# A change to a kernel

A Trainium2 kernel in raw Bass. Each change is traced through the code before it is run; then its result is given, and at the end why.

## The inputs

From the reference program:

~~~python
D_MODEL = 1024
BATCH = 1
SEQ = 256
DEPTH = 2
HEAD_DIM = 64
EPS = 1e-6
A_HEADS = 4
A_PATTERNS = ((128, 1), (512, 4), (2048, 16))
A_BLOCK = 128
ROPE_THETA = 500000.0
ROPE_DIM = HEAD_DIM // 4
R_HEADS = 4
R_QK_DIM = 64
R_V_DIM = 128
R_CHUNK = 128
R_ROPE_THETA = 10000.0
S_CHANNELS = 256
S_GROUP = 16
S_GROUPS = S_CHANNELS // S_GROUP
S_STATE = 64
A_WIDTH = A_HEADS * HEAD_DIM
R_WIDTH = R_HEADS * R_V_DIM
MIX_WIDTH = A_WIDTH + R_WIDTH + S_CHANNELS
IN_SPLITS = (A_WIDTH, A_WIDTH, A_WIDTH, R_HEADS * R_QK_DIM, R_HEADS * R_QK_DIM, R_WIDTH, R_WIDTH, S_CHANNELS)
IN_COLS = sum(IN_SPLITS)
D_FF = 2816
N_EXPERTS = 8
TOP_K = 2
D_FF_EXPERT = 3584
kernel_name = "hybrid_dilated_retention_s5_moe_block"
_drawn_inputs = setup_inputs
def setup_inputs(seed: int = 0) -> dict:
    key = jax.random.key(seed)
    ks = iter(jax.random.split(key, 32))
    f32 = jnp.float32
    L = DEPTH
    NE = (DEPTH + 1) // 2
    NO = DEPTH // 2
    G, P = S_GROUPS, S_STATE
    def nrm(shape, scale):
        return jax.random.normal(next(ks), shape, f32) * scale
    return {
        "x": nrm((BATCH, SEQ, D_MODEL), 1.0),
        "norm1_g": 1.0 + nrm((L, D_MODEL), 0.02),
        "w_in": nrm((L, D_MODEL, IN_COLS), D_MODEL ** -0.5),
        "q_norm_g": 1.0 + nrm((L, HEAD_DIM), 0.02),
        "k_norm_g": 1.0 + nrm((L, HEAD_DIM), 0.02),
        "ret_gn_g": 1.0 + nrm((L, R_WIDTH), 0.02),
        "ssm_a_re": -0.5 + nrm((L, G, P), 0.01),
        "ssm_a_im": jnp.pi * jnp.arange(P, dtype=f32)[None, None, :] + nrm((L, G, P), 0.01),
        "ssm_b_re": nrm((L, G, P, S_GROUP), (2 * S_GROUP) ** -0.5),
        "ssm_b_im": nrm((L, G, P, S_GROUP), (2 * S_GROUP) ** -0.5),
        "ssm_c_re": nrm((L, G, S_GROUP, P), 0.5),
        "ssm_c_im": nrm((L, G, S_GROUP, P), 0.5),
        "ssm_d": nrm((L, S_CHANNELS), 0.5),
        "ssm_log_dt": jax.random.uniform(next(ks), (L, G), f32, math.log(1e-3), math.log(1e-1)),
        "ssm_glu_w": nrm((L, S_CHANNELS, S_CHANNELS), S_CHANNELS ** -0.5),
        "ssm_glu_b": nrm((L, S_CHANNELS), 0.01),
        "w_out": nrm((L, MIX_WIDTH, D_MODEL), MIX_WIDTH ** -0.5),
        "norm2_g": 1.0 + nrm((L, D_MODEL), 0.02),
        "ffn_w_gate": nrm((NE, D_MODEL, D_FF), D_MODEL ** -0.5),
        "ffn_w_up": nrm((NE, D_MODEL, D_FF), D_MODEL ** -0.5),
        "ffn_w_down": nrm((NE, D_FF, D_MODEL), D_FF ** -0.5),
        "moe_router": nrm((NO, D_MODEL, N_EXPERTS), D_MODEL ** -0.5),
        "moe_w_gate": nrm((NO, N_EXPERTS, D_MODEL, D_FF_EXPERT), D_MODEL ** -0.5),
        "moe_w_up": nrm((NO, N_EXPERTS, D_MODEL, D_FF_EXPERT), D_MODEL ** -0.5),
        "moe_w_down": nrm((NO, N_EXPERTS, D_FF_EXPERT, D_MODEL), D_FF_EXPERT ** -0.5),
    }
def setup_inputs(seed=0):
    import zlib
    import numpy as np
    out = dict(_drawn_inputs(seed))
    spreads = {}
    factors = {'q_norm_g': 8.0, 'k_norm_g': 8.0, 'ssm_a_re': 39.228, 'ssm_glu_b': 22.123}
    for name, (base, spread) in spreads.items():
        noise = np.random.default_rng([zlib.crc32(name.encode()), seed]).standard_normal(out[name].shape)
        drawn = base * np.exp(spread * noise) if base else spread * noise
        out[name] = jnp.asarray(drawn.astype(out[name].dtype))
    for name, factor in factors.items():
        out[name] = (out[name] * factor).astype(out[name].dtype)
    return out
~~~

## The kernel

This version passes the check below. Parts that the changes do not touch are left out, as marked.

~~~python
from contextlib import ExitStack
import numpy as np
# ... lines 3 to 8 stand in the diff
AX_X = mybir.AxisListType.X
P = 128
SEQ, D = 256, 1024
NT = SEQ // P
KC = D // P
HD = 64
HEADS = 4
RV = 128
GROUPS, GC, STATES = 16, 16, 64
CH = 8
NCH = SEQ // CH
EPS = 1e-6
BLK = 512
PROJ = 2304
NE = 8
# ... lines 24 to 31 left out
NCONST = _at
# ... lines 33 to 39 left out
NPAR = _at
def constants():
# ... lines 42 to 53 left out
    for nm, theta, rot in (("A", 500000.0, 16), ("R", 10000.0, 64)):
        half = rot // 2
# ... lines 56 to 68 left out
    put("decay", np.stack([np.concatenate([dT[h, 0:P, :], dT[h, P:, P:]], 1) for h in range(HEADS)], 1))
    put("sg", np.stack([np.where(p < 64, -1, 1), np.where(p < 64, 1, -1)], 1))
    put("rev", np.tile(np.arange(NE, 0, -1), (P, 1)))
# ... lines 72 to 79 left out
    return mixer(0), mixer(1)
def trunk(nc, a, out):
    x, w_in, w_out = a["x"], a["w_in"], a["w_out"]
    w_gate, w_up, w_down = a["ffn_w_gate"], a["ffn_w_up"], a["ffn_w_down"]
    m_gate, m_up, m_down = a["moe_w_gate"], a["moe_w_up"], a["moe_w_down"]
    FU = w_gate.shape[2] // 256
    MU = m_gate.shape[3] // BLK
# ... lines 87 to 94 stand in the diff
    BASE = [0, MIX + FFN_TILES]
    gu_at = lambda u: MIX + 2 if u == 0 else MIX + 3 * u + 1
    d_at = lambda u: MIX + 3 * u + (5 if u < FU - 1 else 3)
    mgu_at = lambda u: 4 if u == 0 else 6 * u + 2
    md_at = lambda u: 6 * u + (10 if u < MU - 1 else 6)
    with ExitStack() as ctx:
        def sem(name):
            return ctx.enter_context(nc.semaphore(name))
# ... lines 103 to 187 stand in the diff
            v = cst[:, o:o + n]
            if len(shape) > 1:
                names = "abcd"[:len(shape)]
                v = v.rearrange(f"p ({' '.join(names)}) -> p {' '.join(names)}",
                                **{k: s for k, s in zip(names, shape)})
            return v
        def R(l, name, *shape):
            o, n = PO[name]
            v = par[:, l, o:o + n]
            if len(shape) > 1:
                names = "abcd"[:len(shape)]
                v = v.rearrange(f"p ({' '.join(names)}) -> p {' '.join(names)}",
                                **{k: s for k, s in zip(names, shape)})
            return v
        ident = C("ident")
        x_in, cst_in, par_in, router_in = sem("x_in"), sem("cst_in"), sem("par_in"), sem("router_in")
        tile_in = [sem(f"tile_in{s}") for s in range(RA)]
        tile_used = sem("tile_used")
        mtile_in = [sem(f"mtile_in{s}") for s in range(RM)]
        mtile_used = sem("mtile_used")
        ss_ready, rstd_ready, xs_ready = sem("ss_ready"), sem("rstd_ready"), sem("xs_ready")
        nT_ps, xnT_ready = sem("nT_ps"), sem("xnT_ready")
        proj_ready, u_ready = sem("proj_ready"), sem("u_ready")
        u_out, u_in = sem("u_out"), sem("u_in")
        sincos_arg, trig_ready, poles_ready, prep_ready = (
            sem("sincos_arg"), sem("trig_ready"), sem("poles_ready"), sem("prep_ready"))
        prepT_ps, prepT_ev, K_raw, K_ready, toep_in = (
            sem("prepT_ps"), sem("prepT_ev"), sem("K_raw"), sem("K_ready"), sem("toep_in"))
        x_ps, x_sb, scan_ready, hs_ready, y_ps = (
            sem("x_ps"), sem("x_sb"), sem("scan_ready"), sem("hs_ready"), sem("y_ps"))
        perm_ps, gelu_ready, y_out, z_in = sem("perm_ps"), sem("gelu_ready"), sem("y_out"), sem("z_in")
        glu_ps, sgm_ready, mixS_ready = sem("glu_ps"), sem("sgm_ready"), sem("mixS_ready")
        sq_ready, ssq_ready, rq_ready = sem("sq_ready"), sem("ssq_ready"), sem("rq_ready")
        qk_ready, qr_ready, qkT_ps, qkT_ready = sem("qk_ready"), sem("qr_ready"), sem("qkT_ps"), sem("qkT_ready")
        s_ps, s_masked, negm_ready, exp_ready, p_ready = (
            sem("s_ps"), sem("s_masked"), sem("negm_ready"), sem("exp_ready"), sem("p_ready"))
        pT_ps, PT_ready, att_ps = sem("pT_ps"), sem("PT_ready"), sem("att_ps")
        rs_ps, AT_ready, ry_ps = sem("rs_ps"), sem("AT_ready"), sem("ry_ps")
        var_ready, rvar_ready, mixed_ready = sem("var_ready"), sem("rvar_ready"), sem("mixed_ready")
        mT_ps, mixT_ready, h1_ready = sem("mT_ps"), sem("mixT_ready"), sem("h1_ready")
        sil_ready, hT_ready, h2_ready = sem("sil_ready"), sem("hT_ready"), sem("h2_ready")
        lg_ps, lgm_ready, lge_ready, mask_ready, pos_ps, hot_ready, flag_ready = (
# ... lines 230 to 238 stand in the diff
        block = ctx.enter_context(nc.Block())
        class Steps:
            def __init__(self, eng, s):
                self.eng, self.s, self.n = eng, s, 0
            def add(self, ins):
                ins.then_inc(self.s, 1)
                self.n += 1
# ... lines 246 to 251 left out
        def _(sp):
            sp.dma_start(h[:, :, :], x[0].rearrange("(t p) d -> p t d", p=P)).then_inc(x_in, 16)
            sp.dma_start(cst, a["consts"]).then_inc(cst_in, 16)
            sp.dma_start(par[:, :, :], a["params"]).then_inc(par_in, 16)
            sp.dma_start(router, a["router"]).then_inc(router_in, 16)
            def tile(k, dst_shape, src):
                if k >= RA:
                    sp.wait_ge(tile_used, k - RA + 1)
                v = ringA[k % RA].rearrange("p (c n) -> p c n", c=dst_shape)
                sp.dma_start(v, src).then_inc(tile_in[k % RA], 16)
# ... lines 262 to 272 left out
            k0 = MIX
            tile(k0, KC, rows(w_gate[0], 0, KC, 0, 256))
            tile(k0 + 1, KC, rows(w_up[0], 0, KC, 0, 256))
            with sp.Fori(0, PAIRS) as i:
                for j in range(2):
                    for m, w in ((0, w_gate), (1, w_up), (2, w_down)):
                        kk = k0 + 2 + 3 * j + m
                        sp.wait_ge(tile_used, i * 6 + (kk - RA + 1))
# ... lines 281 to 285 left out
                        sp.dma_start(v, src).then_inc(tile_in[kk % RA], 16)
            tile(k0 + FFN_TILES - 1, 2, w_down[0].rearrange("(u c p) n -> u p c n", c=2, p=P)[FU - 1])
            mixer_tiles(1)
            def mtile(m, e):
                if m < 4:
                    kind, u, half = "gu"[m // 2], 0, m % 2
                elif m >= ET - 2:
                    kind, u, half = "d", MU - 1, m % 2
                else:
                    r = (m - 4) % 6
                    u = (m - 4) // 6 + 1
                    kind, half = "gud"[r // 2], r % 2
                    if kind == "d":
                        u -= 1
                if kind == "d":
                    r0 = (4 * u + 2 * half) * P
# ... lines 302 to 304 left out
                return 4, w[0][e, half * 4 * P:(half + 1) * 4 * P, u * BLK:(u + 1) * BLK].rearrange(
                    "(c p) n -> p c n", p=P)
            def mload(m, e):
                c, src = mtile(m, e)
                sp.dma_start(ringM[m % RM].rearrange("p (c n) -> p c n", c=c), src).then_inc(mtile_in[m % RM], 16)
            def expert_pass(ps):
                used0 = ps * NE * ET
                for m in range(RM):
                    if ps == 0 and m < RA:
                        last = max(k for k in range(BASE[1] + MIX) if k % RA == m)
                        sp.wait_ge(tile_used, last + 1)
# ... lines 316 to 330 stand in the diff
            more = sp.value_load(flag[0:1, 0:1], min_val=0, max_val=1)
            with sp.If(more > 0):
                expert_pass(1)
            sp.wait_ge(out_ready, 1)
            sp.dma_start(out[0].rearrange("(t p) d -> p t d", p=P), h[:, :, :]).then_inc(out_done, 16)
            sp.wait_ge(out_done, 16)
        def s5_setup(l, eng, lk):
            def tt(o, x0, x1, op):
                lk.add(eng.tensor_tensor(o, x0, x1, op))
            def ts(o, x0, s1, s2=None, o0=ALU.mult, o1=None):
                lk.add(eng.tensor_scalar(o, x0, s1, s2, o0, o1) if o1 is not None
                       else eng.tensor_scalar(o, x0, s1, None, o0))
            sg, sg2 = C("sg")[:, 0:1], C("sg")[:, 1:2]
            S = lambda n: pv[:, n, :]
            mag, sn, cs, rden = S(0), S(1), S(2), S(3)
            nr, f1, f2, f3, f4, fre, fim, fs, fns = (S(n) for n in range(9, 18))
            are, aim = R(l, "are"), R(l, "aim")
# ... lines 348 to 425 left out
        def _(pool):
# ... lines 427 to 512 left out
        def _(act):
# ... lines 514 to 535 left out
            def blk(l, b):
                idx = {4: 0, 0: 1, 1: 2, 2: 3, 3: 4}[b]
                act.wait_ge(tile_used, BASE[l] + 2 * (idx + 1))
                for t in range(NT):
                    bank = {4: 4, 0: 0, 1: 2, 2: 4, 3: 0}[b] + t
                    if b == 4:
                        s.activation(proj[:, t, 2048:2304], PB[bank][:, 0:256], ACT.Silu).then_inc(proj_ready, 1)
                    elif b == 3:
                        s.activation(proj[:, t, 1536:1792], PB[bank][:, 0:256], ACT.Copy).then_inc(proj_ready, 1)
                        s.activation(proj[:, t, 1792:2048], PB[bank][:, 256:512], ACT.Silu).then_inc(proj_ready, 1)
                    else:
                        s.activation(proj[:, t, b * BLK:(b + 1) * BLK], PB[bank], ACT.Copy).then_inc(proj_ready, 1)
            norm(0)
            trig(0)
            for l in range(2):
# ... lines 551 to 557 left out
                s.activation(xs[:, :, 0:512], proj[:, :, 0:512], ACT.Square).then_inc(sq_ready, 1)
                blk(l, 1)
                for q in range(4):
                    act.wait_ge(prepT_ps, 8 * l + q + 1)
                    s.activation(Wl[:, 4 * q:4 * q + 4, :].rearrange("p a b -> p (a b)"), PB[6 + q % 2],
                                 ACT.Copy).then_inc(prepT_ev, 1)
                for q in range(4):
                    act.wait_ge(prepT_ps, 8 * l + 4 + q + 1)
                    s.activation(Kall[0:GC, 4 * q:4 * q + 4, :, :].rearrange("p g a b -> p (g a b)"),
                                 PB[6 + q % 2][0:GC, :], ACT.Copy).then_inc(K_raw, 1)
                blk(l, 2)
                for q in range(2):
                    act.wait_ge(qkT_ps, 4 * l + q + 1)
                    s.activation(qkT[:, 2 * q:2 * q + 2, :].rearrange("p a b -> p (a b)"), PB[2 + q],
                                 ACT.Copy).then_inc(qkT_ready, 1)
                blk(l, 3)
                for t in range(NT):
                    for hh in range(HEADS):
# ... lines 576 to 578 left out
                        s.activation(E[:, hh, c0:c1], E[:, hh, c0:c1], ACT.Exp,
                                     bias=st[:, 88 + 4 * t + hh:89 + 4 * t + hh]).then_inc(exp_ready, 1)
                for q in range(2):
                    act.wait_ge(qkT_ps, 4 * l + 2 + q + 1)
                    s.activation(qkT[:, 4 + 2 * q:6 + 2 * q, :].rearrange("p a b -> p (a b)"), PB[4 + q],
                                 ACT.Copy).then_inc(qkT_ready, 1)
                act.wait_ge(y_ps, l + 1)
                s.activation(G.rearrange("p a b -> p (a b)"), PB[7], ACT.Gelu_apprx_tanh).then_inc(gelu_ready, 1)
                for hh in range(HEADS):
                    act.wait_ge(pT_ps, 4 * l + hh + 1)
                    s.activation(PT[:, hh, :], PB[2 + hh % 2][:, 0:384], ACT.Copy).then_inc(PT_ready, 1)
                for j in range(2):
                    act.wait_ge(glu_ps, l + 1)
                    s.activation(sgm[:, j, :, :].rearrange("p a b -> p (a b)"), PB[6][:, 256 * j:256 * j + 256],
                                 ACT.Sigmoid, bias=R(l, "glub")[:, j:j + 1]).then_inc(sgm_ready, 1)
                for c in range(6):
                    act.wait_ge(mT_ps, 3 * l + c // 2 + 1)
                    src = PB[c // 2][:, 256 * (c % 2):256 * (c % 2) + 256]
                    if c < 2:
                        s.activation(xnT[:, c, :], src, ACT.Copy).then_inc(mixT_ready, 1)
                    else:
                        s.activation(xnT[:, c, :], src, ACT.Copy,
                                     scale=R(l, "gn")[:, c - 2:c - 1]).then_inc(mixT_ready, 1)
                act.wait_ge(h1_ready, 4 * (l + 1))
                norm(2 * l + 1)
                if l == 0:
                    trig(1)
                    def silu(used, p):
                        act.wait_ge(tile_used, used)
                        s.activation(fsil[p], PB[p], ACT.Silu).then_inc(sil_ready, 1)
                    silu(gu_at(0), 0)
                    silu(gu_at(1), 1)
                    with act.Fori(0, PAIRS - 1) as i:
                        for j in range(2):
                            act.wait_ge(hT_ready, i * 2 + (j + 1))
                            silu(i * 6 + gu_at(j + 2), j)
                    act.wait_ge(hT_ready, FU - 2)
                    silu(gu_at(FU - 1), 0)
# ... lines 617 to 652 stand in the diff
            with act.If(more > 0):
                expert_pass(1)
        @block.vector
        def _(dve):
            lk = Steps(dve, dve_step)
            v = nc.vector
            dve.wait_ge(par_in, 16)
# ... lines 660 to 663 left out
            for l in range(2):
                PR = 12 * l
                for f in range(2):
# ... lines 667 to 669 left out
                    v.tensor_copy(uTr[:, f, :, :].rearrange("p s k -> p k s"),
                                  PB[6 + f][:, 0:256].rearrange("p (k s) -> p k s", s=CH)).then_inc(u_ready, 1)
# ... lines 672 to 685 left out
                def rope(col, half, cos, sin, tmp, done, val):
                    n = 8 * half
                    for t in range(NT):
# ... lines 689 to 700 left out
                        v.tensor_tensor(x1, q[0], q[1], ALU.subtract).then_inc(done, 1)
                        v.tensor_tensor(x2, q[2], q[3], ALU.add).then_inc(done, 1)
                        dve.wait_ge(done, val + 2 * t + 2)
# ... lines 704 to 707 left out
                v.tensor_copy(flat(xsb), PB[6]).then_inc(x_sb, 1)
# ... lines 709 to 714 left out
                if l:
                    dve.wait_ge(y_out, 16 * CH * l)
                v.tensor_tensor_scan(flat(G), flat(mg), flat(t1), 0.0, ALU.mult, ALU.add).then_inc(scan_ready, 1)
# ... lines 718 to 725 left out
                v.tensor_tensor(Hs[:, :, 1:NCH + 1], t1, t2, ALU.subtract).then_inc(hs_ready, 1)
                for hh in range(HEADS):
                    dve.wait_ge(s_ps, 4 * l + hh + 1)
                    if hh == 0:
                        dve.wait_ge(toep_in, 16 * CH * (l + 1))
# ... lines 731 to 796 left out
                if l == 0:
                    def product(val, p):
                        dve.wait_ge(sil_ready, val)
                        v.tensor_tensor(fhT[p].rearrange("p a b -> p (a b)"), fsil[p], PB[2 + p],
                                        ALU.mult).then_inc(hT_ready, 1)
# ... lines 802 to 823 left out
            v.tensor_tensor(lg, PB[4][:, 0:16].rearrange("p (t e) -> p t e", t=NT), e8(S2(0)),
                            ALU.subtract).then_inc(lgm_ready, 1)
# ... lines 826 to 857 left out
            v.tensor_scalar(flag[:, 0:1], S2(11)[:, 0:1], float(P), None, ALU.is_gt).then_inc(flag_ready, 1)
            v.memset(PH[:, :, NE, :], 0.0).then_inc(first_y, 1)
            def expert_pass(ps):
                if ps:
                    lk.link(v.tensor_scalar(slot, slot, -float(P), None, ALU.add))
                for e in range(NE):
                    for t in range(NT):
                        v.tensor_scalar(PH[:, t, e, :], C("iota"), slot[:, t, e:e + 1], None,
                                        ALU.is_equal).then_inc(hot_ready, 1)
                        v.tensor_scalar(PG[:, t, e, :], C("iota"), slot[:, t, e:e + 1], gate[:, t, e:e + 1],
                                        ALU.is_equal, ALU.mult).then_inc(hot_ready, 1)
# ... lines 869 to 908 stand in the diff
            with dve.If(more > 0):
                expert_pass(1)
            v.memset(rt[:, 0:16], 0.0).then_inc(out_ready, 1)
        @block.tensor
        def _(pe):
            m = nc.tensor.matmul
            tr = nc.tensor.transpose
            pe.wait_ge(cst_in, 16)
            def norm_turn(n):
                for q in range(4):
                    for c in range(2):
                        for t in range(NT):
                            if q == 0 and c == 0:
                                pe.wait_ge(xs_ready, NT * n + t + 1)
                            kc = 2 * q + c
                            last = tr(PB[q][:, 256 * c + 128 * t:256 * c + 128 * t + 128],
                                      xs[:, t, kc * P:(kc + 1) * P], ident)
                    last.then_inc(nT_ps, 1)
            def arrived(k):
                pe.wait_ge(tile_in[k % RA], 16 * (k // RA + 1))
            def block_of(l, b, idx):
                b0 = {4: 4, 0: 0, 1: 2, 2: 4, 3: 0}[b]
                for kh in range(2):
# ... lines 932 to 934 left out
                    for c in range(4):
                        kc = 4 * kh + c
                        if idx == 0:
                            pe.wait_ge(xnT_ready, KC * 2 * l + kc + 1)
# ... lines 939 to 950 left out
            for l in range(2):
# ... lines 952 to 975 left out
                pe.wait_ge(u_in, 16 * CH * (l + 1))
# ... lines 977 to 1088 left out
                if l == 0:
# ... lines 1090 to 1092 left out
                    def gate_up(kk, i, p, first):
                        for which in range(2):
                            w = turns_in(kk + which, i).rearrange("p (c n) -> p c n", c=KC)
                            for j in range(2):
                                for kc in range(KC):
                                    if first and which == 0 and j == 0:
                                        pe.wait_ge(xnT_ready, KC + max(kc + 1, 2))
                                    last = m(PB[2 * which + p][:, 256 * j:256 * j + 256],
                                             w[:, kc, P * j:P * (j + 1)], xnT[:, kc, :],
                                             start=kc == 0, stop=kc == KC - 1)
                            last.then_inc(tile_used, 1)
                    def down(kk, i, p, first, final):
                        w = turns_in(kk, i).rearrange("p (c n) -> p c n", c=2)
                        for j in range(2):
                            for t in range(NT):
                                for n in range(2):
                                    last = m(PB[4 + 2 * n + t], fhT[p][:, j, t * P:(t + 1) * P],
                                             w[:, j, n * BLK:(n + 1) * BLK], start=first and j == 0,
                                             stop=final and j == 1, skip_group_check=True)
                        last.then_inc(tile_used, 1)
# ... lines 1113 to 1129 left out
            for t in range(NT):
                for kc in range(KC):
                    if t == 0:
                        pe.wait_ge(xnT_ready, 3 * KC + kc + 1)
# ... lines 1134 to 1143 left out
            def expert_pass(ps):
                G0 = (NE + 1) * ps
                def gather(e):
                    for half in range(2):
                        for c in range(4):
                            kc = 4 * half + c
                            for t in range(NT):
                                hot = (PH[:, t, e, :] if isinstance(e, int)
                                       else PH[:, t, bass.ds(e, 1), :].rearrange("p a b -> p (a b)"))
                                last = m(PB[1 + 2 * half][:, 128 * c:128 * c + 128], xs[:, t, kc * P:(kc + 1) * P],
                                         hot, start=t == 0, stop=t == NT - 1)
                        last.then_inc(xg_ps, 1)
                def scatter(q):
                    t, n = q // 2, q % 2
                    m(PB[7], PTcur[:, t * P:(t + 1) * P], yb[:, n * BLK:(n + 1) * BLK],
                      start=True, stop=True).then_inc(sc_ps, 1)
                pe.wait_ge(first_y, 1)
                pe.wait_ge(hot_ready, 32 * ps + 4)
                gather(0)
                pe.wait_ge(hot_ready, 32 * ps + 32)
                for e in range(NE):
                    for t in range(NT):
                        c0 = 256 * (e % 2) + 128 * t
                        last = tr(PB[4 + e // 2][:, c0:c0 + 128], PG[:, t, e, :], ident)
                    if e % 2:
                        last.then_inc(gT_ps, 1)
                pe.wait_ge(PTg_ready, 4 * (ps + 1))
# ... lines 1171 to 1192 stand in the diff
                            last = tr(PB[6][:, 128 * k:128 * k + 128], mh[:, u % 2, 128 * k:128 * k + 128], ident)
# ... lines 1194 to 1221 stand in the diff
                    down(MU - 1)
                pe.wait_ge(yA_ready, NE + G0 + 1)
                pe.wait_ge(yD_ready, 2 * (NE + G0 + 1))
                for q in range(4):
                    if q:
# ... lines 1227 to 1234 stand in the diff
            with pe.If(more > 0):
                expert_pass(1)
_WEIGHTS = ["x", "w_in", "w_out", "ffn_w_gate", "ffn_w_up", "ffn_w_down", "moe_w_gate", "moe_w_up", "moe_w_down"]
def small_params(i):
    def cols(v):
        return v.reshape(-1, P).T
    def both(a, b):
# ... lines 1242 to 1245 left out
    for l in range(2):
        br, bi = (i[n][l].transpose(1, 0, 2).reshape(STATES, -1) for n in ("ssm_b_re", "ssm_b_im"))
        cr, ci = (i[n][l].transpose(2, 0, 1).reshape(STATES, -1) for n in ("ssm_c_re", "ssm_c_im"))
        skip = np.zeros((P, GROUPS, GC), np.float32)
        for c in range(GC):
            skip[c, :, c] = i["ssm_d"][l].reshape(GROUPS, GC)[:, c]
# ... lines 1252 to 1258 left out
    return np.ascontiguousarray(np.stack(layers, 1), dtype=np.float32)
# ... lines 1260 to 1274 left out
~~~

## The check

Each version is built for the chip and then run in the instruction-level simulator with its race detector on. The run must end, and the outputs must be finite and agree with the reference within bounds. A version can fail by a data race, a semaphore race, a deadlock, NaN or inf, wrong values, a read of memory that it has not written, or a refusal by the build. The simulator fills memory that was never written with NaN and refuses most reads of bytes that still belong to an earlier tile.

## Change 1, to the kernel above

~~~diff
--- before.py
+++ after.py
@@ -3,6 +3,7 @@
 import concourse.bass as bass
 from concourse import mybir
 F32 = mybir.dt.float32
+F32R = mybir.dt.float32r
 I32 = mybir.dt.int32
 ALU = mybir.AluOpType
 ACT = mybir.ActivationFunctionType
@@ -87,8 +88,9 @@
     assert FU % 2 == 1 and MU % 2 == 1 and FU >= 3 and MU >= 5
     PAIRS = (FU - 1) // 2
     ET = 6 * MU
-    RA, RM = 6, 14
-    assert ET % RM == 0
+    RA, RM = 6, 7
+    RS = 3
+    assert ET % RM == 0 and ET % RS == 0
     ER = ET // RM
     MIX = 14
     FFN_TILES = 3 * FU
@@ -103,85 +105,84 @@
         psum = ctx.enter_context(nc.psum_tensor("psum", [P, 8, BLK], F32))
         PB = [psum[:, b, :] for b in range(8)]
         top = [0]
-        ARENA = 52800
-        arena = ctx.enter_context(nc.sbuf_tensor("arena", [P, ARENA], F32))
-        flag = ctx.enter_context(nc.sbuf_tensor("flag", [P, 2], I32))
+        ARENA = 53152
+        base = -(-nc.sbuf_base // 64) * 64
+        flag = nc.alloc_sbuf_tensor_at("flag", [P, 2], I32, offset=base + 4 * ARENA)
         scr_u = nc.dram_tensor("scratch_u", [256, 256], F32, kind="Internal").ap()
         scr_y = nc.dram_tensor("scratch_y", [256, 256], F32, kind="Internal").ap()
-        def take(*shape, at=None):
+        def take(name, *shape, at=None, dtype=F32):
             n = int(np.prod(shape))
-            o = top[0] if at is None else at
             if at is None:
-                top[0] += n
-            assert o + n <= ARENA, (o + n, ARENA)
-            v = arena[:, o:o + n]
-            names = "abcd"[:len(shape)]
-            if len(shape) > 1:
-                v = v.rearrange(f"p ({' '.join(names)}) -> p {' '.join(names)}",
-                                **{k: s for k, s in zip(names, shape)})
-            return v
-        h = take(NT, D)
-        cst = take(NCONST)
-        par = take(2, NPAR)
-        router = take(KC, NE)
-        xs = take(NT, D)
-        xnT = take(KC, SEQ)
-        st = take(256)
+                at = top[0]
+                top[0] += -(-n // 8) * 8
+            assert at + n <= ARENA, (name, at + n, ARENA)
+            t = nc.alloc_sbuf_tensor_at(name, [P, *shape], dtype, offset=base + 4 * at)
+            return t[tuple(slice(None) for _ in range(len(shape) + 1))]
+        def take_r(name, *shape):
+            return take(name, *shape, dtype=F32R)
+        h = take("h", NT, D)
+        cst = take("cst", NCONST)
+        par = take("par", 2, NPAR)
+        router = take("router", KC, NE)
+        xs = take("xs", NT, D)
+        xnT = take("xnT", KC, SEQ)
+        st = take("st", 256)
         ringA_at = top[0]
-        ringA = [take(2048) for _ in range(RA)]
+        ringA = [take(f"ringA{k}", 2048) for k in range(RA)]
         mix_at = top[0]
-        proj = take(NT, PROJ)
+        proj = take("proj", NT, PROJ)
         qk_at = top[0]
-        qkT = take(8, SEQ)
-        take(256)
-        vt = take(GROUPS, CH + 1, GC, at=qk_at)
-        wt = take(GROUPS, CH, GC, at=qk_at)
+        qkT = take("qkT", 8, SEQ)
+        top[0] += 256
+        vt = take("vt", GROUPS, CH + 1, GC, at=qk_at)
+        wt = take("wt", GROUPS, CH, GC, at=qk_at)
         E_at = top[0]
-        E = take(HEADS, 384)
-        PT = take(HEADS, 384)
-        AT = take(HEADS, 384)
-        Wpre = take(GROUPS, CH, GC, at=E_at)
-        Kall = take(GROUPS, CH, GC, at=E_at + 2048)
-        uTr = take(2, CH, NCH)
-        U = take(GROUPS, NCH)
-        xsb = take(GROUPS, NCH)
-        t1 = take(GROUPS, NCH)
-        t2 = take(GROUPS, NCH)
-        G = take(GROUPS, NCH)
-        Hs = take(GROUPS, NCH + 1)
-        zT = take(2, CH, NCH)
-        sgm = take(2, CH, NCH)
-        cosT = take(GROUPS, NCH)
-        sinT = take(GROUPS, NCH)
-        mg = take(GROUPS, NCH)
-        Mt = take(GROUPS, CH, GC)
-        Wl = take(GROUPS, P)
-        V = take(GROUPS, CH + 1, GC)
-        Tre = take(32, CH + 1)
-        Tim = take(32, CH + 1)
-        ptmp = take(4, 256)
-        pv = take(24, GROUPS)
-        prs = take(GROUPS, CH + 1)
-        tims = take(GROUPS, CH)
-        Bb1 = take(GROUPS, GC)
-        Bb2 = take(GROUPS, GC)
+        E = take("E", HEADS, 384)
+        PT = take("PT", HEADS, 384)
+        AT = take("AT", HEADS, 384)
+        Wpre = take("Wpre", GROUPS, CH, GC, at=E_at)
+        Kall = take("Kall", GROUPS, CH, GC, at=E_at + 2048)
+        uTr = take("uTr", 2, CH, NCH)
+        U = take("U", GROUPS, NCH)
+        xsb = take("xsb", GROUPS, NCH)
+        t1 = take("t1", GROUPS, NCH)
+        t2 = take("t2", GROUPS, NCH)
+        G = take("G", GROUPS, NCH)
+        Hs = take("Hs", GROUPS, NCH + 1)
+        zT = take("zT", 2, CH, NCH)
+        sgm = take("sgm", 2, CH, NCH)
+        cosT = take("cosT", GROUPS, NCH)
+        sinT = take("sinT", GROUPS, NCH)
+        mg = take("mg", GROUPS, NCH)
+        Mt = take("Mt", GROUPS, CH, GC)
+        Wl = take("Wl", GROUPS, P)
+        V = take("V", GROUPS, CH + 1, GC)
+        Tre = take("Tre", 32, CH + 1)
+        Tim = take("Tim", 32, CH + 1)
+        ptmp = take("ptmp", 4, 256)
+        pv = take("pv", 24, GROUPS)
+        prs = take("prs", GROUPS, CH + 1)
+        tims = take("tims", GROUPS, CH)
+        Bb1 = take("Bb1", GROUPS, GC)
+        Bb2 = take("Bb2", GROUPS, GC)
         rtA = xs[:, 1, 512:1024].rearrange("p (a b) -> p a b", a=4)
-        fsil = [take(BLK, at=mix_at + 512 * i) for i in range(2)]
-        fhT = [take(2, SEQ, at=mix_at + 1024 + 512 * i) for i in range(2)]
+        fsil = [take(f"fsil{i}", BLK, at=mix_at + 512 * i) for i in range(2)]
+        fhT = [take(f"fhT{i}", 2, SEQ, at=mix_at + 1024 + 512 * i) for i in range(2)]
         moe_at = mix_at + (RM - RA) * 2048
-        ringM = ringA + [take(2048, at=mix_at + 2048 * i) for i in range(RM - RA)]
-        top[0] = moe_at
-        xgT = take(KC, P)
-        PH = take(NT, NE + 1, P)
+        ringM = ringA + [take(f"ringM{i}", 2048, at=mix_at + 2048 * i) for i in range(RM - RA)]
+        top[0] = -(-moe_at // 16) * 16
+        whi, wlo = take_r("whi", RS, 2048), take_r("wlo", RS, 2048)
+        xgh, xgl = take_r("xgh", KC, P), take_r("xgl", KC, P)
+        mhh, mhl = take_r("mhh", 2, 4, P), take_r("mhl", 2, 4, P)
+        PH = take("PH", NT, NE + 1, P)
         PG_at = top[0]
-        PG = take(NT, NE, P)
-        PTg = take(NE, SEQ)
-        PTcur = take(SEQ)
-        msil = [take(BLK, at=PG_at + BLK * i) for i in range(2)]
-        mh = take(2, BLK, at=PG_at + 2 * BLK)
-        mhT = take(2, 4, P)
-        yb = take(D)
-        rt = take(320)
+        PG = take("PG", NT, NE, P)
+        PTg = take("PTg", NE, SEQ)
+        PTcur = take("PTcur", SEQ)
+        msil = [take(f"msil{i}", BLK, at=PG_at + BLK * i) for i in range(2)]
+        mh = take("mh", 2, BLK, at=PG_at + 2 * BLK)
+        yb = take("yb", D)
+        rt = take("rt", 320)
         assert top[0] <= ARENA, top[0]
         def C(name, *shape):
             o, n = CO[name]
@@ -230,9 +231,10 @@
             sem("lg_ps"), sem("lgm_ready"), sem("lge_ready"), sem("mask_ready"), sem("pos_ps"),
             sem("hot_ready"), sem("flag_ready"))
         gT_ps, PTg_ready, first_y = sem("gT_ps"), sem("PTg_ready"), sem("first_y")
-        xg_ps, xgA_ready, xgD_ready = sem("xg_ps"), sem("xgA_ready"), sem("xgD_ready")
-        msil_ready, mh_ready, mhT_ps, mhT_ready = (
-            sem("msil_ready"), sem("mh_ready"), sem("mhT_ps"), sem("mhT_ready"))
+        xg_ps, xgh_ready, xgl_ready = sem("xg_ps"), sem("xgh_ready"), sem("xgl_ready")
+        whi_ready, wlo_ready = sem("whi_ready"), sem("wlo_ready")
+        msil_ready, mh_ready, mhT_ps, mhh_ready, mhl_ready = (
+            sem("msil_ready"), sem("mh_ready"), sem("mhT_ps"), sem("mhh_ready"), sem("mhl_ready"))
         yA_ready, yD_ready, sc_ps, sc_done, out_ready, out_done = (
             sem("yA_ready"), sem("yD_ready"), sem("sc_ps"), sem("sc_done"), sem("out_ready"), sem("out_done"))
         dve_step, act_step, pool_step, pool_z = sem("dve_step"), sem("act_step"), sem("pool_step"), sem("pool_z")
@@ -316,15 +318,16 @@
                     elif ps == 0:
                         sp.wait_ge(h1_ready, 4 * 2)
                     else:
-                        sp.wait_ge(mtile_used, used0 - RM + m + 1)
+                        sp.wait_ge(wlo_ready, used0 - RM + m + 1)
                     mload(m, 0)
                 with sp.Fori(0, NE - 1) as e:
                     for m in range(ET):
-                        sp.wait_ge(mtile_used, e * ET + (used0 + m + 1))
                         n = m + RM
+                        if n != 8:
+                            sp.wait_ge(wlo_ready, e * ET + (used0 + m + 1 + (n == 7)))
                         mload(n % ET, e + n // ET)
                 for m in range(ET - RM):
-                    sp.wait_ge(mtile_used, (NE - 1) * ET + used0 + m + 1)
+                    sp.wait_ge(wlo_ready, (NE - 1) * ET + used0 + m + 1)
                     mload(m + RM, NE - 1)
             expert_pass(0)
             sp.wait_ge(flag_ready, 1)
@@ -617,36 +620,54 @@
             act.wait_ge(lgm_ready, 1)
             s.activation(rt[:, 0:16], rt[:, 0:16], ACT.Exp).then_inc(lge_ready, 1)
             def expert_pass(ps):
+                n0, k0, G0 = ps * NE * MU, ps * NE * ET, ps * (NE + 1)
+                def high(e, mt):
+                    if isinstance(e, int) and k0 + e * ET + mt < RS:
+                        pass
+                    else:
+                        act.wait_ge(mtile_used, e * ET + (k0 + mt - RS + 1))
+                    act.wait_ge(mtile_in[mt % RM], e * (16 * ER) + 16 * (ps * NE * ER + mt // RM + 1))
+                    s.activation(whi[:, mt % RS, :], ringM[mt % RM], ACT.Copy).then_inc(whi_ready, 1)
+                def gathered(e):
+                    for kc in range(KC):
+                        if kc % 4 == 0:
+                            act.wait_ge(xg_ps, e * 2 + (2 * G0 + kc // 4 + 1))
+                        s.activation(xgh[:, kc, :], PB[1 + 2 * (kc // 4)][:, 128 * (kc % 4):128 * (kc % 4) + 128],
+                                     ACT.Copy, scale=R(1, "g2")[:, kc:kc + 1]).then_inc(xgh_ready, 1)
+                def silu(e, u):
+                    act.wait_ge(mtile_used, e * ET + (k0 + mgu_at(u)))
+                    if u >= 2:
+                        act.wait_ge(mh_ready, e * MU + (n0 + u - 1))
+                    s.activation(msil[u % 2], PB[u % 2], ACT.Silu).then_inc(msil_ready, 1)
+                def turned(e, u):
+                    act.wait_ge(mhT_ps, e * MU + (n0 + u + 1))
+                    s.activation(mhh[:, u % 2, :, :].rearrange("p a b -> p (a b)"), PB[6],
+                                 ACT.Copy).then_inc(mhh_ready, 1)
+                def expert(e, final):
+                    for c in range(ET):
+                        if c + RS - 1 < ET or not final:
+                            high(e, c + RS - 1)
+                        for u in range(MU):
+                            if mgu_at(u) == c + 1:
+                                silu(e, u)
+                            if u and mgu_at(u) - 2 == c + 1:
+                                turned(e, u - 1)
+                        if c + 1 == mgu_at(MU - 1):
+                            gathered(e + 1)
+                            turned(e, MU - 1)
+                    act.wait_ge(mh_ready, e * MU + (n0 + MU))
+                    act.wait_ge(mtile_used, e * ET + (k0 + ET))
+                    s.activation(yb[:, 0:BLK], PB[4], ACT.Copy).then_inc(yA_ready, 1)
+                for mt in range(RS - 1):
+                    high(0, mt)
                 for q in range(4):
                     act.wait_ge(gT_ps, 4 * ps + q + 1)
                     s.activation(PTg[:, 2 * q:2 * q + 2, :].rearrange("p a b -> p (a b)"), PB[4 + q],
                                  ACT.Copy).then_inc(PTg_ready, 1)
-                def gathered(val):
-                    act.wait_ge(xg_ps, val)
-                    for kc in range(4):
-                        s.activation(xgT[:, kc, :], PB[1][:, 128 * kc:128 * kc + 128], ACT.Copy,
-                                     scale=R(1, "g2")[:, kc:kc + 1]).then_inc(xgA_ready, 1)
-                gathered(2 * (NE + 1) * ps + 1)
-                with act.Fori(0, NE) as e:
-                    n0, k0 = ps * NE * MU, ps * NE * ET
-                    def silu(u):
-                        act.wait_ge(mtile_used, e * ET + (k0 + mgu_at(u)))
-                        s.activation(msil[u % 2], PB[u % 2], ACT.Silu).then_inc(msil_ready, 1)
-                    def turned(u):
-                        act.wait_ge(mhT_ps, e * MU + (n0 + u + 1))
-                        s.activation(mhT[:, u % 2, :, :].rearrange("p a b -> p (a b)"), PB[6],
-                                     ACT.Copy).then_inc(mhT_ready, 1)
-                    silu(0)
-                    for u in range(1, MU):
-                        if u >= 2:
-                            act.wait_ge(mh_ready, e * MU + (n0 + u - 1))
-                        silu(u)
-                        turned(u - 1)
-                    gathered(e * 2 + (2 * (NE + 1) * ps + 3))
-                    turned(MU - 1)
-                    act.wait_ge(mh_ready, e * MU + (n0 + MU))
-                    act.wait_ge(mtile_used, e * ET + (k0 + ET))
-                    s.activation(yb[:, 0:BLK], PB[4], ACT.Copy).then_inc(yA_ready, 1)
+                gathered(0)
+                with act.Fori(0, NE - 1) as e:
+                    expert(e, False)
+                expert(NE - 1, True)
             act.wait_ge(flag_ready, 1)
             more = act.value_load(flag[0:1, 0:1], min_val=0, max_val=1)
             expert_pass(0)
@@ -869,40 +890,65 @@
                 v.memset(yb[:, 0:BLK], 0.0).then_inc(yA_ready, 1)
                 v.memset(yb[:, BLK:D], 0.0).then_inc(yD_ready, 1)
                 v.memset(PTcur, 0.0).then_inc(yD_ready, 1)
-                def gathered(val):
-                    dve.wait_ge(xg_ps, val)
-                    for kc in range(4, KC):
-                        v.tensor_scalar(xgT[:, kc, :], PB[3][:, 128 * (kc - 4):128 * (kc - 3)],
-                                        R(1, "g2")[:, kc:kc + 1], None, ALU.mult).then_inc(xgD_ready, 1)
+                n0, k0, G0 = ps * NE * MU, ps * NE * ET, ps * (NE + 1)
+                s0 = 4 * G0
+                def low(e, mt):
+                    dve.wait_ge(whi_ready, e * ET + (k0 + mt + 1))
+                    v.tensor_tensor(wlo[:, mt % RS, :], ringM[mt % RM], whi[:, mt % RS, :].bitcast(F32),
+                                    ALU.subtract).then_inc(wlo_ready, 1)
+                def gathered(e):
+                    for kc in range(KC):
+                        dve.wait_ge(xgh_ready, e * KC + (KC * G0 + kc + 1))
+                        v.scalar_tensor_tensor(xgl[:, kc, :], PB[1 + 2 * (kc // 4)][:, 128 * (kc % 4):128 * (kc % 4) + 128],
+                                               R(1, "g2")[:, kc:kc + 1], xgh[:, kc, :].bitcast(F32),
+                                               ALU.mult, ALU.subtract).then_inc(xgl_ready, 1)
+                def product(e, u):
+                    dve.wait_ge(msil_ready, e * MU + (n0 + u + 1))
+                    if u >= 2:
+                        dve.wait_ge(mhT_ps, e * MU + (n0 + u - 1))
+                    v.tensor_tensor(mh[:, u % 2, :], msil[u % 2], PB[2 + u % 2], ALU.mult).then_inc(mh_ready, 1)
+                def turned(e, u):
+                    dve.wait_ge(mhh_ready, e * MU + (n0 + u + 1))
+                    v.tensor_tensor(mhl[:, u % 2, :, :].rearrange("p a b -> p (a b)"), PB[6],
+                                    mhh[:, u % 2, :, :].rearrange("p a b -> p (a b)").bitcast(F32),
+                                    ALU.subtract).then_inc(mhl_ready, 1)
                 def scattered(q, val):
                     t, n = q // 2, q % 2
                     dve.wait_ge(sc_ps, val)
                     hn = h[:, t, n * BLK:(n + 1) * BLK]
                     v.tensor_tensor(hn, hn, PB[7], ALU.add).then_inc(sc_done, 1)
+                def expert(e, final):
+                    for c in range(ET):
+                        if c + RS - 1 < ET or not final:
+                            low(e, c + RS - 1)
+                        for u in range(MU):
+                            if mgu_at(u) == c + 1:
+                                product(e, u)
+                            if u and mgu_at(u) - 2 == c + 1:
+                                if u <= 4:
+                                    if u > 1:
+                                        dve.wait_ge(sc_done, e * 4 + (s0 + u - 1))
+                                    scattered(u - 1, e * 4 + (s0 + u))
+                                turned(e, u - 1)
+                        if c + 1 == mgu_at(MU - 1):
+                            gathered(e + 1)
+                            turned(e, MU - 1)
+                    dve.wait_ge(mtile_used, e * ET + (k0 + ET))
+                    v.tensor_copy(yb[:, BLK:D], PB[5]).then_inc(yD_ready, 1)
+                    hot = PTg[:, e, :] if isinstance(e, int) else PTg[:, bass.ds(e, 1), :].rearrange("p a b -> p (a b)")
+                    v.tensor_copy(PTcur, hot).then_inc(yD_ready, 1)
                 dve.wait_ge(h1_ready, 8)
-                gathered(2 * (NE + 1) * ps + 2)
-                with dve.Fori(0, NE) as e:
-                    n0 = ps * NE * MU
-                    s0 = ps * 4 * (NE + 1)
-                    for u in range(MU):
-                        dve.wait_ge(msil_ready, e * MU + (n0 + u + 1))
-                        if u >= 2:
-                            dve.wait_ge(mhT_ps, e * MU + (n0 + u - 1))
-                        v.tensor_tensor(mh[:, u % 2, :], msil[u % 2], PB[2 + u % 2],
-                                        ALU.mult).then_inc(mh_ready, 1)
-                        if u < 4:
-                            if u:
-                                dve.wait_ge(sc_done, e * 4 + (s0 + u))
-                            scattered(u, e * 4 + (s0 + u + 1))
-                    gathered(e * 2 + (2 * (NE + 1) * ps + 4))
-                    dve.wait_ge(mtile_used, e * ET + (ps * NE * ET + ET))
-                    v.tensor_copy(yb[:, BLK:D], PB[5]).then_inc(yD_ready, 1)
-                    dve.wait_ge(PTg_ready, 4 * (ps + 1))
-                    v.tensor_copy(PTcur, PTg[:, bass.ds(e, 1), :].rearrange("p a b -> p (a b)")).then_inc(yD_ready, 1)
+                for mt in range(RS - 1):
+                    low(0, mt)
+                gathered(0)
+                dve.wait_ge(PTg_ready, 4 * (ps + 1))
+                with dve.Fori(0, NE - 1) as e:
+                    expert(e, False)
+                expert(NE - 1, True)
                 for q in range(4):
-                    dve.wait_ge(sc_done, ps * 4 * (NE + 1) + 4 * NE + q)
-                    scattered(q, ps * 4 * (NE + 1) + 4 * NE + q + 1)
-                dve.wait_ge(sc_done, (ps + 1) * 4 * (NE + 1))
+                    dve.wait_ge(sc_done, s0 + 4 * NE + q)
+                    scattered(q, s0 + 4 * NE + q + 1)
+                dve.wait_ge(sc_done, s0 + 4 * (NE + 1))
             dve.wait_ge(flag_ready, 1)
             more = dve.value_load(flag[0:1, 0:1], min_val=0, max_val=1)
             expert_pass(0)
@@ -1171,22 +1217,23 @@
                 with pe.Fori(0, NE) as e:
                     n0, s0 = ps * NE * MU, ps * 4 * (NE + 1)
                     def came(mt):
-                        pe.wait_ge(mtile_in[mt % RM], e * (16 * ER) + 16 * (ps * NE * ER + mt // RM + 1))
-                        return ringM[mt % RM]
-                    def gate_up(u):
-                        mt = 0 if u == 0 else 6 * u - 2
-                        if u >= 2:
-                            pe.wait_ge(mh_ready, e * MU + (n0 + u - 1))
-                        for which in range(2):
-                            for half in range(2):
-                                w = came(mt + 2 * which + half).rearrange("p (c n) -> p c n", c=4)
-                                for c in range(4):
-                                    kc = 4 * half + c
-                                    if u == 0 and which == 0:
-                                        pe.wait_ge(xgD_ready if half else xgA_ready, e * 4 + (4 * G0 + c + 1))
-                                    last = m(PB[2 * which + u % 2], xgT[:, kc, :], w[:, c, :],
-                                             start=kc == 0, stop=kc == KC - 1)
-                                last.then_inc(mtile_used, 1)
+                        pe.wait_ge(wlo_ready, e * ET + (ps * NE * ET + mt + 1))
+                        return whi[:, mt % RS, :], wlo[:, mt % RS, :]
+                    def three(o, ah, al, bh, bl, start, stop):
+                        m(o, ah, bh, start=start, stop=False, skip_group_check=True)
+                        m(o, ah, bl, start=False, stop=False, skip_group_check=True)
+                        return m(o, al, bh, start=False, stop=stop, skip_group_check=True)
+                    def gate_or_up(u, which):
+                        mt = (0 if u == 0 else 6 * u - 2) + 2 * which
+                        for half in range(2):
+                            wh, wl = (w.rearrange("p (c n) -> p c n", c=4) for w in came(mt + half))
+                            for c in range(4):
+                                kc = 4 * half + c
+                                if u == 0 and which == 0:
+                                    pe.wait_ge(xgl_ready, e * KC + (KC * G0 + kc + 1))
+                                last = three(PB[2 * which + u % 2], xgh[:, kc, :], xgl[:, kc, :],
+                                             wh[:, c, :], wl[:, c, :], kc == 0, kc == KC - 1)
+                            last.then_inc(mtile_used, 1)
                     def turn(u):
                         pe.wait_ge(mh_ready, e * MU + (n0 + u + 1))
                         for k in range(4):
@@ -1194,28 +1241,34 @@
                         last.then_inc(mhT_ps, 1)
                     def down(u):
                         mt = 6 * u + 8 if u < MU - 1 else 6 * u + 4
-                        pe.wait_ge(mhT_ready, e * MU + (n0 + u + 1))
+                        pe.wait_ge(mhl_ready, e * MU + (n0 + u + 1))
                         for half in range(2):
-                            w = came(mt + half).rearrange("p (c n) -> p c n", c=2)
+                            wh, wl = (w.rearrange("p (c n) -> p c n", c=2) for w in came(mt + half))
                             for c in range(2):
                                 j = 2 * half + c
                                 for n in range(2):
-                                    last = m(PB[4 + n], mhT[:, u % 2, j, :], w[:, c, n * BLK:(n + 1) * BLK],
-                                             start=u == 0 and j == 0, stop=u == MU - 1 and j == 3,
-                                             skip_group_check=True)
+                                    cols = slice(n * BLK, (n + 1) * BLK)
+                                    last = three(PB[4 + n], mhh[:, u % 2, j, :], mhl[:, u % 2, j, :],
+                                                 wh[:, c, cols], wl[:, c, cols],
+                                                 u == 0 and j == 0, u == MU - 1 and j == 3)
                             last.then_inc(mtile_used, 1)
-                    for u in range(MU):
-                        gate_up(u)
-                        if u == 0:
+                    gate_or_up(0, 0)
+                    gate_or_up(0, 1)
+                    for u in range(1, MU):
+                        if u >= 2:
+                            pe.wait_ge(mh_ready, e * MU + (n0 + u - 1))
+                        else:
+                            pe.wait_ge(xgl_ready, e * KC + (KC * G0 + KC))
                             pe.wait_ge(yA_ready, e + (G0 + 1))
                             pe.wait_ge(yD_ready, e * 2 + (2 * G0 + 2))
-                        if u < 4:
-                            if u:
-                                pe.wait_ge(sc_done, e * 4 + (s0 + u))
-                            scatter(u)
-                        if u:
-                            turn(u - 1)
-                            down(u - 1)
+                        gate_or_up(u, 0)
+                        if u <= 4:
+                            if u > 1:
+                                pe.wait_ge(sc_done, e * 4 + (s0 + u - 1))
+                            scatter(u - 1)
+                        turn(u - 1)
+                        gate_or_up(u, 1)
+                        down(u - 1)
                     pe.wait_ge(sc_done, e * 4 + (s0 + 4))
                     gather(e + 1)
                     turn(MU - 1)
@@ -1227,8 +1280,7 @@
                         pe.wait_ge(sc_done, 4 * (NE + G0) + q)
                     scatter(q)
                 pe.wait_ge(sc_done, 4 * (NE + G0 + 1))
-                pe.wait_ge(xgA_ready, 4 * (NE + G0 + 1))
-                pe.wait_ge(xgD_ready, 4 * (NE + G0 + 1))
+                pe.wait_ge(xgl_ready, KC * (NE + G0 + 1))
             pe.wait_ge(flag_ready, 1)
             more = pe.value_load(flag[0:1, 0:1], min_val=0, max_val=1)
             expert_pass(0)
~~~

### Trace

1. Hunks in order.
- `F32R` is added.
- `RM` goes 14 to 7 and `RS = 3` is new. With `MU = 7`, `ET = 42`, `ER = 6`.
- The single `arena` becomes named tensors through `alloc_sbuf_tensor_at`, and `ARENA` becomes 53152. New float32r tensors are `whi`, `wlo`, `xgh`, `xgl`, `mhh`, `mhl`.
- New semaphores: `xgh_ready`, `xgl_ready`, `whi_ready`, `wlo_ready`, `mhh_ready`, `mhl_ready`.
- SP: ring refills wait on `wlo_ready` instead of `mtile_used`. In the `Fori`, the wait for `n == 8` is dropped and the one for `n == 7` is raised by one.
- ACT: `high`, `gathered` over PB[1] and PB[3], and the `expert` loop.
- DVE: `low`, `gathered`, `product`, `turned`, `scattered`.
- PE: `three` matmuls per product, a reordered `u` loop, and a final wait on `xgl_ready`.

2. Space. 4 × 53152 = 212,608 bytes, plus 8 for `flag`, plus up to 63 of alignment. The old total was 211,208. The Trainium skill's page "SBUF — State Buffer" gives about 208 KiB usable, about 212,800 bytes. That leaves about 200 bytes before alignment. `nc.sbuf_base` is not printed, so the fit is close but not disproved. The MoE part after `moe_at` takes 12288 + 2048 + 2048 + 2304 + 2048 + 2048 + 256 + 1024 + 320 = 24,384 words, plus 2048 for the ring, which is smaller than the former ring and buffers together.

3. SP refill in the loop. `low(e, mt)` is the last reader of `ringM[mt % 7]`, and it waits on `whi_ready`, so `wlo_ready >= k+1` covers both readers of tile k.
- e=0, m=0: n=7, wait 0+0+1+1 = 2, so tiles 0 and 1 are read. Slot 0 is refilled.
- m=1: n=8, no wait. Slot 1 held tile 1, and the wait for 2 already passed on the SP sequencer.
- e=3: wait 128 covers tiles 126 and 127, which sit in slots 0 and 1.
- Other m: wait e·42+m+1 covers tile m of slot m % 7.
- The tail loop (e=7) waits at every m.

Can the raised wait block? Tile 1 needs only loads already issued: in the prologue for e=0, at m=36 of the previous trip otherwise. The dropped wait is covered by the one before it.

4. SP prologue. Slot 6 is `ringM0` at `mix_at`, loaded after `h1_ready >= 8`. Slots 0 to 5 keep their `tile_used` waits. For pass 1, `wlo_ready >= 336-7+m+1` covers the last seven tiles.

5. `high`. The wait is `mtile_used >= e*42 + mt - 2`, meaning PE has finished tile k-3, which used the same `whi`/`wlo` slot. It is skipped only for k < 3 with an integer e. In the `Fori`, e=0 and mt=2 waits for 0.
- mt=42 at e=0: slot 0, `mtile_in >= 16*7`. Loads into slot 0 are tiles 0, 7, …, 42, which is seven.
- With `final`, c=40 and 41 are skipped, so the `high` count is 2 + 7·42 + 40 = 336, matching SP and PE.

The `wlo` rewrite follows `whi_ready`, so it inherits the same PE wait.

6. First writes into memory that held mixer data. `whi` starts at mix_at+2048. That overlays `proj` (to +4608), `qkT`, and part of `E`. ACT's first `high` follows `lgm_ready` and `flag_ready`, both later than the mixer of layer 1, whose end is `h1_ready`. `PH` and `rt` also move within dead mixer data. Each new name is written before it is read: `xgh`/`xgl` by `gathered`, `mhh`/`mhl` by `turned`, `msil` and `mh` by `silu` and `product`. `msil` over `PG` follows the `gT_ps` waits, and `mh` follows `msil_ready`.

7. Deadlock, per expert. `mgu_at` gives 4, 8, 14, …, 38.
- PE tile order: g0 0-1, u0 2-3, g1 4-5, [scatter, turn 0], u1 6-7, d0 8-9, g2 10-11, and so on.
- ACT at c=3: `high(5)` needs used ≥ 3, then `silu(0)` needs 4.
- c=4: `high(6)` needs 4. c=5: `high(7)` needs 5, then `turned(0)` needs `turn(0)`.
- `turn(0)` needs tiles 4 and 5 (provided) and `mh_ready` from `product(0)`, which DVE issues at c=3.
- At c=37: `high(39)`, `silu(6)`, then `gathered(e+1)`. The gather comes after `down(5)`, tiles 38 and 39. DVE issues `low(39)` before `product(6)`, so PE reaches it.
- Tiles 40 and 41 come at c=38 and 39, after `turned(6)`. `turn(6)` needs only `product(6)`, and `down(6)` then receives both.

No cycle appears.

8. `gathered` and the PSUM banks. ACT issues eight activations: kc 0-3 read `PB[1]` after `xg_ps >= 1`, and kc 4-7 read `PB[3]`. Each increments `xgh_ready` by one. DVE runs `dve.wait_ge(xgh_ready, ... kc + 1)` and then reads `PB[1 + 2*(kc//4)][:, 128*(kc%4):...]`.
- kc=0: DVE waits for 1 and reads PB[1] columns 0:128.
- ACT's kc=1 activation has no wait in front of it and reads PB[1] columns 128:256 immediately after kc=0.

Does anything order DVE's kc=0 read against ACT's kc=1, 2, 3 reads? DVE waits only on the first increment, and ACT waits on nothing from DVE. Both cover all 128 partitions of bank 1. The Trainium skill's page "PSUM — Partial Sum Buffer" states that a ScalarE read and a VectorE read of one bank and quadrant at once collide, at disjoint columns too. The old code kept ACT on PB[1] and DVE on PB[3]. The same overlap occurs on PB[3] for kc 4 to 7. It is present from `gathered(0)` in pass 0, on every schedule.

9. Remaining PSUM uses.
- PB[6]: DVE `turned` follows `mhh_ready`. The next `turn` follows `down`, which waited on `mhl_ready`.
- PB[1] and PB[3] rewritten by `gate_or_up(1, ·)`: `xgl_ready >= e*8 + 8` is waited first.
- `gather(e+1)` over PB[1], PB[3]: the last readers are `silu(5)` and `product(5)`, covered by `turn(5)` on `mh_ready`.
- PB[4], PB[5]: `down(0)` follows the `yA_ready` and `yD_ready` waits.
- PB[7]: `sc_done` waits for u > 1. For u=1, the previous trip's wait for e·4+4 covers it.
- `xgh` rewrite follows `xg_ps`, raised after all gate and up matmuls of the expert.

10. Operands. `scalar_tensor_tensor` and `turned` each take one PSUM tensor input. Whether ACT and DVE may write float32r, or how it is rounded, the Trainium skill does not say. A build refusal stays possible but is not shown. The three-term split drops only low×low.

11. Weighing. The SP change that looks suspicious closes through `+ (n == 7)`, and the counts and the loop order close. The unordered ACT and DVE reads of PB[1] and PB[3] in `gathered` remain, certain on every schedule, first met at `gathered(0)`. A refusal over space or float32r would come earlier but is only possible. The forecast is a PSUM bank conflict, with some chance that the detector lets read against read pass.

Verdict before the run: it fails with a data race (chance of passing: 30 in 100).

### Result

The version failed with a data race.

~~~text
PsumBankConflict: PSUM bank conflict (core 0): DVE READ(psum) and the earlier Activation READ(psum) both use PSUM bank 1, partitions 0-31, and nothing orders them: the earlier instruction is Activation instruction #166 and engine DVE is only synchronized with Activation instructions through #163.
Prior Instruction I-1593 : ACT Activation out=[dt.float32r@xgh_102_set+384:[[1024, 128], [1, 128]]] in=[dt.float32@psum_set+896:[[4096, 128], [1, 128]], 0, dt.float32@par_52_set+2001:[[3980, 128], [1, 1]], 0] func=ActivationFunctionType.Copy  update:S[xgh_ready]++1
Current Instruction I-3123 : DVE TensorScalarPtr wait:S[xgh_ready]>=1 out=[dt.float32r@xgl_103_set:[[1024, 128], [1, 128]]] in=[dt.float32@psum_set+512:[[4096, 128], [1, 128]], dt.float32@par_52_set+1998:[[3980, 128], [1, 1]], dt.float32@xgh_102_set:[[1024, 128], [1, 128]]] op0=AluOpType.mult reverse0=False op1=AluOpType.subtract reverse1=False apply_transpose=False is_tensor_scalar_addr=False is_scalar_tensor_tensor=True is_tensor_tensor_scan=False negate_second_output=False  update:S[xgl_ready]++1
~~~

## Trying a fix

Step 8 found this fault. ACT #166 is the kc=3 activation: psum+896 is bank 1, column 384, and its output is xgh+384. DVE's `xgh_ready>=1` reaches only #163, kc=0. Each DVE read must wait for all four ACT reads of its bank.

~~~diff
--- before.py
+++ after.py
@@ -899,5 +899,5 @@
                 def gathered(e):
                     for kc in range(KC):
-                        dve.wait_ge(xgh_ready, e * KC + (KC * G0 + kc + 1))
+                        dve.wait_ge(xgh_ready, e * KC + (KC * G0 + 4 * (kc // 4) + 4))
                         v.scalar_tensor_tensor(xgl[:, kc, :], PB[1 + 2 * (kc // 4)][:, 128 * (kc % 4):128 * (kc % 4) + 128],
                                                R(1, "g2")[:, kc:kc + 1], xgh[:, kc, :].bitcast(F32),
~~~

DVE now starts on PB[1] after four `xgh_ready` increments and on PB[3] after eight, so ACT has left each bank. ACT's next read of either bank follows PE work that waits for `xgl_ready`. No cycle arises, since ACT's activations wait only on `xg_ps`. Totals and space stay as they were. The remaining risk is a later fault that the early stop hid, in the float32r values or the ring waits; the recount of those waits found none. Chance of passing: 82 in 100.

The patched version passed the check.

The run confirms the patch; the patched version was not run on a chip. It cures the fault at both banks, since the same line guards `PB[3]`, and adds no wait on ACT. It gives up DVE's reads of a bank between ACT's reads of the same bank, the very overlap at fault. The cause's "must wait for all four ACT reads" is too strong: making ACT wait for DVE's reads would also supply an order.

## Why change 1 failed

The rule, from the Trainium skill's page "PSUM — Partial Sum Buffer": two engines that access one bank and quadrant at the same time collide, read against read and disjoint columns included. Before the change, ACT's `gathered` read only `PB[1]` and DVE's only `PB[3]`. A chip can be harmed wherever two such reads overlap in time: that page reports error status 1004 and mostly wrong data for colliding readers.

The trace in hindsight. The forecast was right, and step 8 decided it. Its second overlap, on `PB[3]`, is not in the message, but the patched version removes it too. Step 9 is false in one reason: for PB[7] at u=1 it names the previous trip's wait, but at e=0 there is no previous trip. There the last earlier reader is ACT's copy of `PB[7]` into `PTg`, and `pe.wait_ge(PTg_ready, 4 * (ps + 1))` before the loop orders it, so the conclusion holds. Step 2 is false in "which is smaller": the former eight ring tiles past `ringA` and the former buffers take 16,384 + 10,048 = 26,432 words, exactly the new 24,384 + 2,048. Steps 2 and 10 left the space and the float32r outputs open; the build accepted both. The detector does flag read against read.

To carry over. When a change makes ACT and DVE both read one PSUM bank in column blocks, check that every read of one engine is ordered, before or after, against every read of the other on the same partitions. A wait that counts only the block it needs leaves the first engine's later reads of the bank unordered; counting all of them, or making the first engine wait in turn, supplies the order.
